# A change to a kernel

A Trainium2 kernel in raw Bass. Each change is traced through the code before it is run; then its result is given, and at the end why.

## The inputs

From the reference program:

~~~python
D_MODEL = 1024
BATCH = 1
SEQ = 256
DEPTH = 2
CHUNK = 64
N_MIXERS = 2
HEAD_SIZE = 64
N_HEADS = D_MODEL // HEAD_SIZE
D_FF = 4 * D_MODEL
CONV_WIDTH = 3
D_DECAY_LORA = 64
D_AAA_LORA = 64
D_MV_LORA = 32
D_GATE_LORA = 160
N_CONV_LAYERS = (DEPTH + 1) // 2
N_RWKV_LAYERS = DEPTH // 2
N_VRES = max(N_RWKV_LAYERS - 1, 0)
N_MOD = 6
NORM_EPS = 1e-6
GN_EPS = 64e-5
Q_BLOCK = 128
HEAD_DIM = 64
A_HEADS = D_MODEL // HEAD_DIM
A_KV_HEADS = 4
IDX_HEADS = 8
IDX_DIM = 64
TOPK_MAX = 256
B_HEADS = D_MODEL // HEAD_DIM
D_FF_2 = 4 * D_MODEL
ROPE_THETA = 10000.0
EPS = 1e-6
N_A = DEPTH // 2
N_B = DEPTH - N_A
A_Q = A_HEADS * HEAD_DIM
A_KV = A_KV_HEADS * HEAD_DIM
A_QI = IDX_HEADS * IDX_DIM
A_IN = A_Q + 2 * A_KV + A_QI + IDX_DIM + IDX_HEADS
A_SPLITS = [A_Q, A_Q + A_KV, A_Q + 2 * A_KV, A_Q + 2 * A_KV + A_QI, A_Q + 2 * A_KV + A_QI + IDX_DIM]
B_QK = B_HEADS * HEAD_DIM
B_KV_IN = 2 * B_QK + B_HEADS
_drawn_inputs = setup_inputs
def setup_inputs(seed=0):
    out = dict(first_inputs(seed))
    for name, value in second_inputs(seed + 1).items():
        if name != "x":
            out[name + "_2"] = value
    return out
def setup_inputs(seed=0):
    import zlib
    import numpy as np
    out = dict(_drawn_inputs(seed))
    spreads = {}
    factors = {'rw_w1': 6.603,
     'rw_w2': 5.769,
     'rw_a0': 2.797,
     'rw_a1': 3.127,
     'rw_a2': 2.884,
     'rw_ln_w': 2.964,
     'rw_ln_b': 4.306,
     'g_kv_2': 29.45,
     'g_attn_b_2': 28.976,
     'g_mlp_2': 4.816,
     'g_final_2': 30.468}
    for name, (base, spread) in spreads.items():
        noise = np.random.default_rng([zlib.crc32(name.encode()), seed]).standard_normal(out[name].shape)
        drawn = base * np.exp(spread * noise) if base else spread * noise
        out[name] = __import__('jax').numpy.asarray(drawn.astype(out[name].dtype))
    for name, factor in factors.items():
        out[name] = (out[name] * factor).astype(out[name].dtype)
    return out
~~~

## The kernel

This version passes the check below. Parts that the changes do not touch are left out, as marked.

~~~python
import itertools
from contextlib import ExitStack
import concourse.bass as bass
import numpy as np
from concourse import mybir
ALU = mybir.AluOpType
ACT = mybir.ActivationFunctionType
F32 = mybir.dt.float32
F32R = mybir.dt.float32r
AX_X = mybir.AxisListType.X
P = 128
SEQ = 256
# ... lines 13 to 17 left out
HD = 64
HEADS = D // HD
PAIRS = HEADS // 2
SLOTS = PAIRS // 2
CHUNK = 64
CHUNKS = SEQ // CHUNK
UC = 256
# ... lines 25 to 29 left out
DECAY = float(np.exp(-0.5))
# ... lines 31 to 34 left out
VEC_ADA_B, VEC_NORM_G, VEC_CONV_W, VEC_MU = 0, 96, 128, 152
VEC_W0, VEC_A0, VEC_KK, VEC_KA, VEC_RK, VEC_LNW, VEC_LNB = 200, 208, 216, 224, 232, 240, 248
VEC_C, VEC_FINAL, VEC_GA, VEC_GKV, VEC_GB, VEC_GMLP, VEC_GFIN = 256, 264, 272, 280, 288, 296, 312
N_VEC = 320
# ... lines 39 to 45 stand in the diff
for _part in CONST_PARTS:
    _at = CONST_AT[-1]
    for _name, _n in _part:
        CONST_COLS[_name] = (_at, _at + _n)
# ... lines 50 to 52 left out
def constant_table():
    t = np.zeros((P, N_CONST), np.float32)
    def put(name, a):
        lo, hi = CONST_COLS[name]
        t[:, lo:hi] = np.asarray(a, np.float32).reshape(P, hi - lo)
    i = np.arange(P)
    same_head = (i[:, None] // HD) == (i[None, :] // HD)
    put("ident", np.eye(P))
    put("mean", np.full((P, P), 1.0 / D))
    put("ones", np.ones((P, P)))
    put("head_ones", same_head)
    put("head_mean", same_head / HD)
    rot = np.zeros((P, P))
    for m in range(P):
        d = m % HD
# ... lines 68 to 75 stand in the diff
    pos = np.arange(SEQ)
    put("resets", np.broadcast_to(pos % CHUNK != 0, (P, SEQ)))
    inv = np.float32(1.0) / (np.float32(10000.0) ** (np.arange(0, HD, 2, dtype=np.float32) / np.float32(HD)))
    ang = inv.astype(np.float32)[:, None] * pos.astype(np.float32)[None, :]
    put("cos", np.tile(np.cos(ang), (4, 1)))
    put("sin", np.tile(np.sin(ang), (4, 1)))
    tok = np.arange(QT)[None, :, None] * P + i[:, None, None]
    packed = lambda a: np.concatenate([a[:, 0, 0:P], a[:, 1, :]], 1)
    put("admit", packed(np.where(pos[None, None, :] < (tok // CHUNK + 1) * CHUNK, 0.0, NEG)))
    put("causal", packed(np.where(pos[None, None, :] <= tok, 0.0, NEG)))
    return t
def build(nc, A, out):
    with ExitStack() as ctx:
        sems = {}
        def sem(name):
            if name not in sems:
                sems[name] = ctx.enter_context(nc.semaphore(name))
            return sems[name]
# ... lines 94 to 101 left out
        def new(name, shape, dt=F32):
            return at(name, shape, here(4 * int(np.prod(shape[1:]))), dt)
# ... lines 104 to 116 left out
        z_hi, z_lo = (at(n, FM, o, F32R) for n, o in zip(("z_hi", "z_lo"), act_off[2:]))
# ... lines 118 to 126 left out
        const = [at(f"const{i}", [P, n], o) for i, (n, o) in enumerate(zip(part_cols, const_off))]
# ... lines 128 to 135 left out
        rstd = new("rstd", [P, 3, SEQ])
        c_rep = new("c_rep", [P, KT, 32])
        def c_(name):
            lo, hi = CONST_COLS[name]
# ... lines 140 to 146 stand in the diff
        KEYS = (P, SEQ)
        QUERY = (slice(0, P), slice(P, PACK))
        HALF = D // 2
# ... lines 150 to 189 left out
        PACKED = [P, 2, CHUNKS, CHUNK]
        DOUBLE = [P, 2, CHUNKS, 2 * CHUNK]
        next_at = [0, 0]
        def pair_new(name, shape, dt=F32):
            off = act_off[0] + next_at[0]
            next_at[0] += 4 * int(np.prod(shape[1:]))
            assert next_at[0] <= 4 * FMB
            return at(name, shape, off)
        def scratch_new(name, shape):
            off = scr_off + next_at[1]
            next_at[1] += 4 * int(np.prod(shape[1:]))
            assert next_at[1] <= 26 * 1024
            return at(name, shape, off)
        v_tok, inv_t, bk_tok = [], [], []
        for i in range(2):
            v_tok.append(pair_new(f"v_tok{i}", PACKED))
            inv_t.append(pair_new(f"inv_t{i}", PACKED))
            bk_tok.append(pair_new(f"bk_tok{i}", [P, 2, 2, CHUNKS, CHUNK]))
        nb_t, nk_t = ([pair_new(f"{n}{i}", DOUBLE) for i in range(2)] for n in ("nb_t", "nk_t"))
        ar = [scratch_new("ar0", DOUBLE)]
        b_fm, k_fm = (scratch_new(n, PACKED) for n in ("b_fm", "k_fm"))
# ... lines 211 to 217 stand in the diff
        t1 = at("t1", PACKED, rstd_off)
        y_wkv, g_wkv = tmp, sq
        q_fm = at("q_fm", FM, r_off[0])
# ... lines 221 to 249 left out
        acc_first = ctx.enter_context(nc.psum_tensor("acc_first", [P, 2, 2, SEQ], F32))
        acc = [acc_first[:, i, :, :] for i in range(2)] + [ctx.enter_context(nc.psum_tensor(f"acc{i}", [P, 2, SEQ], F32)) for i in (2, 3)]
        gram_first = acc_first[:, :, :, :].rearrange("p m a s -> p m (a s)").rearrange("p m (c q) -> p m c q", c=CHUNKS)
        un_pair = ctx.enter_context(nc.psum_tensor("un", [P, 2, 2, SEQ], F32))
        side_pair = ctx.enter_context(nc.psum_tensor("side", [P, 2, 2, SEQ], F32))
        un = [un_pair[:, i, :, :] for i in range(2)]
        stat_ps, misc = side_pair[:, 0, :, :], side_pair[:, 1, :, :]
# ... lines 257 to 260 left out
        GROUP_PE = {**{s: {("t1", 3, 1): ("bonus", s - 2), ("dx", 3, 1): ("var", s - 2)} for s in (2, 3)},
                    4: {0: ("bonus", 2), 2: ("var", 2), 7: ("bonus", 3)}}
        GROUP_ACT = {**{s: {("t1", 2, 0): (("square", s - 2),), ("t1", 4, 0): (("shift", s - 2),),
                            ("t1", 4, 1): (("ln", s - 2), ("exp", s - 2), ("square_root", s - 2))} for s in (2, 3)},
# ... lines 265 to 278 left out
        def cols(w, c0, n=UC, r0=0):
# ... lines 280 to 345 left out
        inv_of = [inv_t[2], inv_t[0], inv_t[1], at("inv_t3", PACKED, r_off[4] + 6 * 1024)]
# ... lines 347 to 397 left out
        def raw_tile(t):
            return (acc[0], acc[1], stat_ps, misc)[t][:, 0, :] if t < 4 else acc[2 + t % 2][:, (t - 4) // 2, :]
        def turned_tile(t):
            return acc[t % 4][:, t // 4, :]
        ADA_SETS = 12
        ADA_PIECES = 4
# ... lines 404 to 423 left out
        WEIGHED_AT = dict(zip((0, 1, 2, 3, 4, 5, 6, 7, 18, 19, 20, 21, 22, 23, 24, 26, 27, 28, 29, 30, 31, 32, 33, 34, 35, 36, 37, 38), [k for k in ADA_LOADS if is_weighed(k)]))
# ... lines 425 to 438 left out
        def ada_sums(s):
            return un[0] if s in (1, LAST_SET) else misc
        def ada_turns(s):
            return un[0][:, 0, :] if s == LAST_SET else stat_ps[:, s % 2, :]
        WKV_LEVELS = range(1, 6)
        wkv_prepare = [("vt", 0, 0), ("t1", 1, 0), ("t1", 1, 1), ("gk", 0, 0), ("dx", 1, 0), ("tok", 0, 0), ("dx", 1, 1),
                       ("t1", 2, 0), ("tok", 0, 1), ("t1", 2, 1), ("dx", 2, 0), ("nk", 0, 0), ("dx", 2, 1)]
        for j in (3, 4):
            wkv_prepare += [("t1", j, 0), ("t1", j, 1), ("dx", j, 0), ("dx", j, 1)]
# ... lines 448 to 454 stand in the diff
            return m.rearrange("p (b two s) -> p b two s", two=2, s=1 << j)
        def early(m, j):
            return joined(m, j)[:, :, 0, :]
        def late(m, j):
            return joined(m, j)[:, :, 1, :]
        def wkv_steps(slot):
            if slot == 0:
                yield from ((step, 0, j, q) for step, j, q in (NEXT_GRAM, NEXT_START, NEXT_NB))
            if slot == SLOTS:
                yield from ((step, slot - 1, j, q) for step, j, q in wkv_chain)
                return
            for n, (step, j, q) in enumerate(wkv_prepare + LAST_STEPS[min(slot, 1)]):
                of_next = step in ("gb", "start", "nb")
                if slot + of_next < SLOTS:
                    yield step, slot + of_next, j, q
                if slot:
                    yield from ((step, slot - 1, c, 0) for (step, c, _), after in zip(wkv_chain, WKV_CHAIN_AFTER) if after == n)
        def step_key(slot, n, step, j, q):
            return n if slot == SLOTS else (step, j, q)
        HEAD = (slice(0, HD), slice(HD, P))
        def pair_banks(b, p):
            if b == 0 and p == 1:
                return acc[2], acc[3]
            return (acc[0], acc[1]) if p < (PAIRS_BESIDE if b else A_BESIDE) else (un[0], un[1])
        four_banks = (acc[3], acc[2], acc[3], un[0])
        def two_pairs(b, at_=0):
            return flat(b)[:, at_:at_ + P].rearrange("p (q s) -> p q s", q=2)
        def half_bank(b, at_):
            return flat(b)[:, 2 * P * at_:2 * P * (at_ + 1)].rearrange("p (c q) -> p c q", c=CHUNKS)
# ... lines 484 to 490 left out
        def _(sp):
            def load_unit(u):
                if u >= NSTAGE:
                    sp.wait_ge(lo_made, 2 * (u - NSTAGE + 1))
                if u == BESIDE_SLOT[0] + NSTAGE:
                    sp.wait_ge(sem("y_done"), CHUNKS)
                if u == BESIDE_SLOT[1] + NSTAGE:
                    sp.wait_ge(sem("y_done"), CHUNKS * 3)
# ... lines 499 to 519 left out
            for u in range(NU):
                if u == U_MLP[0] + 8:
                    sp.dma_start(const[1][:], A["const_table"][:, CONST_AT[1]:CONST_AT[2]]).then_inc(sem("const_mid_in"), 16)
                    sp.wait_ge(sem("x_ready"), x_done(N_MLP0))
                    for (lo, hi, _), name in zip(LORA_COLS, ("rw_w1", "rw_a1", "rw_g1")):
# ... lines 525 to 540 left out
                if u == U_F:
                    sp.wait_ge(sem("x_ready"), x_done(N_MLP2))
                    sp.dma_start(b_f[:], A["b_f_2"].unsqueeze(0).to_broadcast([P // HEADS, HEADS])).then_inc(bf_loaded, 16)
# ... lines 544 to 563 left out
            sem(n) for n in ("lora1_scaled", "lora1_done", "lora1_out", "lora1_turned", "lora2_done", "lora2_out"))
        xx_ready, mix_ready, mix_hi, mix_lo = (sem(n) for n in ("xx_ready", "mix_ready", "mix_hi", "mix_lo"))
        ka_mixed, kk0_ready, kksq_ready, ss_done, ss_ready, ss_root = (sem(n) for n in ("ka_mixed", "kk0_ready", "kksq_ready", "ss_done", "ss_ready", "ss_root"))
        cum_ready, exp_ready, built = (sem(n) for n in ("cum_ready", "exp_ready", "built"))
# ... lines 568 to 574 stand in the diff
        rk_ready, ycsq_ready, gn_var_done, gv_root, bonus_done, bonus_ready, bonus_shifted, bonus_gated, weighed, scaled, group_done, last_done = (
            sem(n) for n in ("rk_ready", "ycsq_ready", "gn_var_done", "gv_root", "bonus_done", "bonus_ready", "bonus_shifted",
                             "bonus_gated", "weighed", "scaled", "group_done", "last_done"))
        rot_done, rope_done, ki_copied, cos_done, kdup_ready = (sem(n) for n in ("rot_done", "rope_done", "ki_copied", "cos_done", "kdup_ready"))
# ... lines 579 to 586 left out
        def _(pool):
            G = nc.gpsimd
            chain = sem("pool_chain")
            count = [0]
            def link(ins):
                count[0] += 1
                ins.then_inc(chain, 1)
                pool.wait_ge(chain, count[0])
            pool.wait_ge(sem("lora1_loaded"), 16 * 3)
            pool.wait_ge(ada_summed, len(WEIGHED_SETS))
            for lo, hi, which in LORA_COLS:
                mu = vecT[:, VEC_MU + 8 * which:VEC_MU + 8 * which + 8].unsqueeze(2).to_broadcast([P, KT, hi - lo])
                G.tensor_tensor(lora1_mu[:, :, lo:hi], lora1[:, :, lo:hi], mu, ALU.mult).then_inc(lora1_scaled, 1)
            for m in range(KT):
                pool.wait_ge(mix_hi, m + 1)
                G.tensor_tensor(h_lo[:, m, :], mixf[:, m % 4, :], h_hi[:, m, :].bitcast(F32), ALU.subtract).then_inc(mix_lo, 1)
# ... lines 603 to 606 left out
            def build_bk(s):
                pool.wait_ge(sem("rw_ready"), s + 1)
                pool.wait_ge(sem("exp_ready"), 2 * s + 2)
                pool.wait_ge(tok_done, s)
                pool.wait_ge(gk_done, s)
                t = slice(2 * s, 2 * s + 2)
                G.tensor_tensor(b_fm[:].rearrange("p q c s -> p (q c s)"), rw_a[:, t, :].rearrange("p q s -> p (q s)"),
                                w_inv[:].rearrange("p q s -> p (q s)"), ALU.mult)
                G.tensor_tensor(k_fm[:].rearrange("p q c s -> p (q c s)"), rw_k[:, t, :].rearrange("p q s -> p (q s)"),
                                w_inv[:].rearrange("p q s -> p (q s)"), ALU.mult)
            def build_ar(s):
                if s == 2:
                    pool.wait_ge(lo_made, 2 * (BESIDE_SLOT[1] + 1))
                if s == 3:
                    pool.wait_ge(y_done, CHUNKS)
                t = slice(2 * s, 2 * s + 2)
                m, nkk, wc = packed(ar[SLOT_AR[s]][:]), in_chunks(rw_kk[:, t, :]), in_chunks(w_cum[:])
                G.tensor_copy(m[:, :, 0:1], nkk[:, :, 0:1])
                G.tensor_tensor(m[:, :, 1:CHUNK], nkk[:, :, 1:CHUNK], wc[:, :, 0:CHUNK - 1], ALU.mult)
                link(G.tensor_tensor(m[:, :, CHUNK:2 * CHUNK], in_chunks(rw_r[:, t, :]), wc, ALU.mult))
                G.engine_nop().then_inc(built, 1)
# ... lines 628 to 637 stand in the diff
                pool.wait_ge(y_out, CHUNKS * (j + 1))
                t = slice(*GN_GROUPS[j])
                G.tensor_tensor(rw_k[:, t, :], y_wkv[:, t, :], rw_k[:, t, :], ALU.mult).then_inc(weighed, 1)
            def group_gate(j):
                pool.wait_ge(bonus_shifted, j + 1)
                t = slice(*GN_GROUPS[j])
                G.tensor_tensor(rw_v[:, t, :], rw_v[:, t, :], g_wkv[:, t, :], ALU.mult).then_inc(bonus_gated, 1)
            def group_add(j):
                pool.wait_ge(scaled, j + 1)
                pool.wait_ge(bonus_gated, j + 1)
                t = slice(*GN_GROUPS[j])
# ... lines 649 to 674 stand in the diff
            group_add(2)
            group_weigh(3)
            pool.wait_ge(const_b_in, 16)
            pool.wait_ge(tables_made, 1)
            for r in range(N_ROPE):
# ... lines 680 to 683 left out
                G.tensor_tensor(rope_c[:, 0:n, :], rope_in[r % 2][:, 0:n, :], cos_root.unsqueeze(1).to_broadcast([P, n, SEQ]), ALU.mult)\
                    .then_inc(sem("cos_done"), 1)
                if r in (ROPE_K, ROPE_Q, ROPE_Q + 1):
# ... lines 687 to 689 left out
                    for s in range(2):
                        pool.wait_ge(hi_made, 2 * u + s + 1)
                        for kt in range(KT // 2 * s, KT // 2 * (s + 1)):
                            ins = G.tensor_tensor(w_lo[u % 2][:, kt, :], stage[u % NSTAGE][:, kt, :], w_hi[u % 2][:, kt, :].bitcast(F32), ALU.subtract)
                        ins.then_inc(lo_made, 1)
            pool.wait_ge(sem("cumk_ready"), 8)
            for p in range(PAIRS):
                if p >= 2:
                    pool.wait_ge(logits_read, PAIRS + p - 1)
                for qt in range(QT):
                    ins = G.tensor_tensor(pair_bias[p % 2][:, :, QUERY[qt]], causal[:, QUERY[qt]].unsqueeze(1).to_broadcast([P, 2, KEYS[qt]]),
# ... lines 701 to 703 left out
        def _(act):
            A_ = nc.scalar.activation
            def split_half(u, s):
# ... lines 707 to 714 left out
                if u == U_F:
                    A_(four_of(w_hi[u % 2], half), four_times(stage[u % NSTAGE], half), ACT.Copy).then_inc(hi_made, 1)
                    return
                A_(w_hi[u % 2][:, half, 0:n], stage[u % NSTAGE][:, half, 0:n], ACT.Copy).then_inc(hi_made, 1)
# ... lines 719 to 723 left out
            def link(ins):
                count[0] += 1
                ins.then_inc(chain, 1)
                act.wait_ge(chain, count[0])
# ... lines 728 to 746 left out
            def scale_high(n, a):
                if n in TURNED:
                    act.wait_ge(rms_ready, QT * n + a + 1)
                    A_(x_piece(xs_of(n), a, 1), x_piece(x, a, 1), ACT.Copy, scale=rms[:, a:a + 1]).then_inc(xs_high_made, 1)
# ... lines 751 to 788 left out
            def tiles_high(n, tiles, dst, gain_):
                for t in tiles:
# ... lines 791 to 795 left out
                    A_(dst[:, t, :], raw_tile(t), ACT.Copy, scale=gain_[:, t:t + 1]).then_inc(h_hi_made, 1)
# ... lines 797 to 824 left out
            def norm_split(n, gain_, shift, later=None, between=None):
                base = H_BASE[n]
                for t in range(KT):
# ... lines 828 to 835 left out
                    A_(h_hi[:, t, :], tmp[:, t, :], ACT.Copy).then_inc(h_hi_made, 1)
                if later is not None:
                    split(later)
            def row_copy(r, low, high):
                act.wait_ge(row_done, r + 1)
                A_(gate_rows[r][:, 0:HALF], flat(low), ACT.Copy)
                A_(gate_rows[r][:, HALF:D], flat(high), ACT.Copy).then_inc(row_out, 1)
            def z_split(zc, j):
                act.wait_ge(zf_ready, zf_count(zc))
                A_(z_hi[:, 2 * j:2 * j + 2, :], zf[zc % 2][:], ACT.Copy).then_inc(z_hi_made, 1)
            def evac(u, v, dst, scale=1.0):
                act.wait_ge(unit_done, u + 1)
                A_(dst, un[v % 2][:], ACT.Copy, scale=scale).then_inc(un_free, 1)
            def mlp(m, n_next, gain_next=None):
                u, v, zc = U_MLP[m], V_MLP[m], Z_MLP[m]
                for g in range(GROUPS):
                    for j in range(UPD):
# ... lines 853 to 856 left out
                        else:
                            act.wait_ge(unit_done, uu + 1)
                            A_(up_sum[j % 2][:], up_pair[j % 2][:, :, 1, :], ACT.Copy).then_inc(low_copied, 1)
# ... lines 860 to 886 left out
            def copy_set(i):
# ... lines 888 to 896 left out
                A_(ada_row[i % 2][:], ada_sums(i)[:, i % 2, :], ACT.Copy).then_inc(ada_copied, 1)
# ... lines 898 to 919 left out
            def mix_split(m):
                act.wait_ge(mix_ready, m + 1)
                A_(mix_dst[m // KT][:, m % KT, :], mixf[:, m % 4, :], ACT.Copy).then_inc(mix_hi, 1)
# ... lines 923 to 929 left out
            def wkv_build(s):
                if s:
                    act.wait_ge(built, s)
# ... lines 933 to 935 left out
            def lora1_outs():
                act.wait_ge(lora1_done, 1)
                A_(lora_tok[:, :, 0:RD], side_row[:, :, 0:RD], ACT.Tanh).then_inc(lora1_out, 1)
                A_(lora_tok[:, :, RD:P], side_row[:, :, RD:P], ACT.Copy).then_inc(lora1_out, 1)
                A_(lora_tok[:, :, P:2 * P], side_row[:, :, P:2 * P], ACT.Sigmoid).then_inc(lora1_out, 1)
                A_(lora_tok[:, :, 2 * P:3 * P].rearrange("p a (g c) -> p a g c", g=4),
                   side_row[:, :, 2 * P:P + RG].unsqueeze(2).to_broadcast([P, QT, 4, RG - P]), ACT.Sigmoid).then_inc(lora1_out, 1)
            def lora1_turned_out():
                act.wait_ge(lora1_turned, 1)
                A_(lora_h[:, 0:2, :], stat_ps[:, :, :], ACT.Copy).then_inc(lora1_out, 1)
                A_(lora_h[:, 2, :], misc[:, 0, :], ACT.Copy).then_inc(lora1_out, 1)
            def lora2_outs(half):
                for n in range(4):
# ... lines 949 to 951 left out
                    A_(rw_a[:, t, :], acc[n // 2][:, n % 2, :], ACT.Sigmoid, bias=vecT[:, VEC_A0 + t:VEC_A0 + t + 1]).then_inc(lora2_out, 1)
                    A_(rw_c[:, t, :], acc[2 + n // 2][:, n % 2, :], ACT.Sigmoid, bias=vecT[:, VEC_W0 + t:VEC_W0 + t + 1]).then_inc(lora2_out, 1)
# ... lines 954 to 991 left out
            for k in range(4):
                act.wait_ge(lora2_done, 4 + k + 1)
                A_(g_wkv[:, 2 * k:2 * k + 2, :], acc[k][:], ACT.Copy).then_inc(lora2_out, 1)
# ... lines 995 to 998 left out
            A_(end_of[:, 0, :, :], chunk_ends[:, 0, :, :], ACT.Exp, scale=-DECAY).then_inc(chain_input, 1)
            for rows, to in zip(HEAD, HEAD[::-1]):
                A_(end_of[to, 1, :, :], chunk_ends[rows, 1, :, :], ACT.Exp, scale=-DECAY).then_inc(chain_input, 1)
            def cross_operands(s, half):
                if half == 0:
                    act.wait_ge(built, s + 1)
                    if s == 0:
                        act.wait_ge(lo_made, 2 * (BESIDE_SLOT[1] + 1))
                    if s >= 2:
                        act.wait_ge(y_done, CHUNKS * (s - 1))
                A_(ar_crossed[s][HEAD[1 - half]], ar[SLOT_AR[s]][HEAD[half], 1, :, :], ACT.Copy).then_inc(chain_input, 1)
            def value_evac(j, bank):
                act.wait_ge(unit_done, U_RWV + j + 1)
                act.wait_ge(sem("rw_ready"), 2)
                A_(rw_v[:, 2 * j:2 * j + 2, :], bank[:], ACT.Copy).then_inc(un_free, 1)
            def beside_steps(slot, n):
                if slot == 0:
# ... lines 1016 to 1020 left out
                    if n == ("t1", 5, 1):
                        value_evac(3, misc)
                if (slot, n) in SPLIT_HIGH:
                    split_half(U_RWO + (slot > 0), SPLIT_HIGH[slot, n])
                if slot < SLOTS and n in CROSSED_AT[min(slot, 1)]:
                    cross_operands(slot, CROSSED_AT[min(slot, 1)].index(n))
            def rw_split(j):
# ... lines 1028 to 1031 left out
                act.wait_ge(y_done, CHUNKS * (SLOTS - 1 if j < 2 else SLOTS))
                A_(z_hi[:, 2 * j:2 * j + 2, :], rw_k[:, 2 * j:2 * j + 2, :], ACT.Copy).then_inc(z_hi_made, 1)
            def group_step(step, j):
                t = slice(*GN_GROUPS[j])
                if step == "high":
                    rw_split(j)
                elif step == "square":
                    act.wait_ge(y_out, CHUNKS * (j + 1))
                    A_(rw_kk[:, t, :], y_wkv[:, t, :], ACT.Square).then_inc(ycsq_ready, 1)
                elif step == "ln":
                    act.wait_ge(gn_var_done, j + 1)
                    link(A_(rw_kk[:, t, :], gn_bank[:, :, :], ACT.Ln, bias=eps_group))
                elif step == "exp":
                    link(A_(rw_kk[:, t, :], rw_kk[:, t, :], ACT.Exp, scale=-0.5))
                elif step == "square_root":
                    A_(rw_r[:, t, :], rw_kk[:, t, :], ACT.Square).then_inc(gv_root, 1)
                else:
                    act.wait_ge(bonus_ready, j + 1)
# ... lines 1050 to 1055 stand in the diff
                    if step == "vt":
                        act.wait_ge(v_done, s + 1)
                        act.wait_ge(lo_made, 2 * (BESIDE_SLOT[0] + 1))
                        for m in range(2):
                            A_(v_tok[SLOT_SET[s]][:, m, :, :], half_bank(un[m], 1), ACT.Copy).then_inc(tok_out, 1)
                    elif step == "tok":
# ... lines 1062 to 1069 stand in the diff
                    elif step == "rhs":
                        act.wait_ge(rhs_done, CHUNKS * s + j + 1)
                        A_(wkv_rhs[:], two_pairs(stat_ps), ACT.Copy).then_inc(rhs_out, 1)
                    elif step == "u":
                        if 0 < j < CHUNKS - 1:
                            act.wait_ge(state_ready, (CHUNKS - 1) * s + j)
                            for m in range(2):
                                ins = A_(state_kept[:, m, :], state[(j - 1) % 2][:, m, :], ACT.Copy, scale=w_end[:, 2 * s + m, j:j + 1])
# ... lines 1078 to 1083 stand in the diff
            group_step("square", 3)
            split_half(U_RWO + 2, 0)
            split_half(U_RWO + 2, 1)
            group_step("ln", 3)
# ... lines 1088 to 1092 left out
            row_copy(2, stat_ps, misc)
            last_splits(U_RWO, N_MLP1)
            norm_split(N_MLP1, gain[:, 3, :], mods[1][:, 24:32], U_MLP[1] + 1)
            row_copy(3, stat_ps, misc)
# ... lines 1097 to 1106 left out
            def pair_scale(b, p):
                act.wait_ge(sum_ready, b + p + 1)
                for o in range(2):
                    m = pair_probs[p % 2][:, o, QUERY[0]]
                    ins = A_(m, m, ACT.Copy, scale=pair_stat[p % 2][:, 2, 0, o:o + 1])
                ins.then_inc(p0_ready, 1)
            def pair_turned_out(b, p):
# ... lines 1114 to 1116 left out
                for o in range(2):
                    ins = A_(pair_turned[:, o, :, :], flat((stat_ps, misc)[o])[:, 0:3 * P].rearrange("p (c q) -> p c q", c=3), ACT.Copy)
                ins.then_inc(pt_out, 1)
            def four_high(b, j):
                act.wait_ge(pv_done, b + 2 * j + 2)
                A_(z_hi[:, 2 * j:2 * j + 2, :], four_banks[j][:], ACT.Copy).then_inc(z_hi_made, 1)
            def rope_load(u, v, r, n, scale=1.0):
# ... lines 1124 to 1126 left out
                A_(rope_in[r % 2][:, 0:n, :], un[v % 2][:, 0:n, :], ACT.Copy, scale=scale).then_inc(un_free, 1)
            rope_load(U_KI, V_A, ROPE_KI, 1)
            split(U_KI + 2)
            for j in range(2):
                rope_load(U_QI + j, V_A + 1 + j, ROPE_QI + j, 2)
                if j == 1:
                    act.wait_ge(rope_done, ROPE_KI + 1)
                    A_(ki_fm[HD:P, 0, :], ki_fm[0:HD, 0, :], ACT.Copy).then_inc(ki_copied, 1)
                split(U_QI + j + 2)
            rope_load(U_KA, V_A + 3, ROPE_K, 2)
            def score_relus(qt):
                act.wait_ge(score_done, qt + 1)
                for n in range(IDX_HEADS // 2):
# ... lines 1140 to 1142 left out
                    A_(score_r[n % 2][:, :, 0:KEYS[qt]], acc[n][:, :, 0:KEYS[qt]], ACT.Relu).then_inc(score_relu, 1)
# ... lines 1144 to 1158 left out
            for o, src in enumerate(HEAD):
                for to in HEAD:
                    A_(by_tile[to, :, o, :], kA_fm[src, :, :], ACT.Copy).then_inc(kdup_ready, 1)
# ... lines 1162 to 1194 left out
            A_(root_row, flat(acc[0])[:, 0:SEQ], ACT.Copy).then_inc(root_row_out, 1)
# ... lines 1196 to 1208 left out
            for m in range(1, B_BESIDE - 1):
                split(U_F + m + 2)
                if m in (3, 4):
                    for r in range(4):
                        act.wait_ge(f_bcast, m - 2)
                        A_(cum_k[:, 8 * (m - 3) + 2 * r:8 * (m - 3) + 2 * r + 2, :], acc[r][:], ACT.Copy).then_inc(cumk_ready, 1)
# ... lines 1215 to 1241 left out
        def _(dve):
# ... lines 1243 to 1245 left out
            def link(ins):
                count[0] += 1
                ins.then_inc(chain, 1)
                dve.wait_ge(chain, count[0])
# ... lines 1250 to 1477 left out
            V.tensor_copy(c_rep[:], c_silu.unsqueeze(2).to_broadcast([P, KT, 32])).then_inc(rep_ready, 1)
# ... lines 1479 to 1489 left out
            def weigh(slot):
# ... lines 1491 to 1494 left out
                to = ada_sum[n // ADA_PIECES % 2]
                dve.wait_ge(ada_landed[ada_slot(k) - ADA_ONCE], 16 * ada_landing(k))
                for t in range(2):
                    rows, by = ada_buf[ada_slot(k)][:, t, :], c_silu[:, 2 * q + t:2 * q + t + 1]
                    if q == 0 and t == 0:
                        if n >= 2 * ADA_PIECES:
                            dve.wait_ge(ada_summed, n // ADA_PIECES - 1)
                        V.tensor_scalar(to[:], rows, by, None, ALU.mult).then_inc(ada_weighed, 1)
                    else:
                        dve.wait_ge(ada_weighed, 2 * n + t)
                        V.scalar_tensor_tensor(out=to[:], in0=rows, scalar=by, in1=to[:], op0=ALU.mult, op1=ALU.add).then_inc(ada_weighed, 1)
# ... lines 1506 to 1596 left out
            for j in range(8):
# ... lines 1598 to 1612 left out
                        ins = V.tensor_tensor_scan(rw_c[:, t, :], c_("resets"), rw_c[:, t, :], 0.0, ALU.mult, ALU.add)
                    ins.then_inc(cum_ready, 1)
                if j == 6:
                    for k in range(4):
                        dve.wait_ge(ss_done, k + 1)
                        V.tensor_scalar(tmp[:, 2 * k:2 * k + 2, :], acc[k][:], 1e-24, None, ALU.max).then_inc(ss_ready, 1)
# ... lines 1619 to 1627 left out
            V.tensor_tensor(first_ar[:, :, 1:CHUNK], nkk[:, :, 1:CHUNK], wc[:, :, 0:CHUNK - 1], ALU.mult)
            link(V.tensor_tensor(first_ar[:, :, CHUNK:2 * CHUNK], by_chunk(rw_r[:, 0:2, :]), wc, ALU.mult))
            V.engine_nop().then_inc(built, 1)
# ... lines 1631 to 1633 left out
            def beside_steps(slot, n):
                if slot == 0 and n == ("vt", 0, 0):
                    split(U_RWV + 3)
                    mixer_inputs(2)
                    dve.wait_ge(chain_input, 3)
# ... lines 1639 to 1644 left out
            bc4 = lambda m, n: m.unsqueeze(1).to_broadcast([P, n, m.shape[-1]])
            in_line = lambda m: m.rearrange("p c s -> p (c s)")
            in_pairs = lambda m: m.unsqueeze(1).unsqueeze(1).to_broadcast([P, 2, CHUNKS, m.shape[-1]])
            def rw_split(j):
                dve.wait_ge(z_hi_made, Z_RW + j + 1)
                t = slice(2 * j, 2 * j + 2)
                V.tensor_tensor(z_lo[:, t, :], rw_k[:, t, :], z_hi[:, t, :].bitcast(F32), ALU.subtract).then_inc(z_lo_made, 1)
            def group_step(step, j):
                t = slice(*GN_GROUPS[j])
# ... lines 1654 to 1656 left out
                elif step == "bonus":
                    dve.wait_ge(bonus_done, j + 1)
                    V.tensor_tensor(rw_v[:, t, :], bonus_bank[:, :, :], rw_v[:, t, :], ALU.mult).then_inc(bonus_ready, 1)
                elif step == "add_eps":
                    dve.wait_ge(gv_root, j + 1)
                    V.scalar_tensor_tensor(out=s, in0=gn_bank[:, :, :], scalar=GN_EPS, in1=rw_r[:, t, :], op0=ALU.add, op1=ALU.mult).then_inc(eps_added, 1)
                elif step == "root":
                    dve.wait_ge(eps_added, j + 1)
                    link(V.scalar_tensor_tensor(out=s, in0=s, scalar=-3.0, in1=r, op0=ALU.add, op1=ALU.mult))
# ... lines 1666 to 1696 stand in the diff
                        ins = V.tensor_tensor(x_, late(flat(acc[2 + q])[:, 2 * P:4 * P], j), x_, ALU.add)
                        if j < WKV_LEVELS[-1]:
                            link(ins)
                            ins = V.transpose(in_line(xn), in_line(xt))
                        ins.then_inc(inv_ready, 1)
                    elif step == "sy":
                        c = j
                        if c < CHUNKS - 1:
# ... lines 1705 to 1708 left out
                            for m in range(2):
                                last, new_s = w_end[:, 2 * s + m, c:c + 1], two_pairs(misc)[:, m, :]
                                if c == 0:
                                    ins = V.tensor_scalar(state[0][:, m, :], new_s, last, None, ALU.mult)
                                else:
# ... lines 1714 to 1723 stand in the diff
            split_half(U_RWO + 2, 0)
            split_half(U_RWO + 2, 1)
            group_step("add_eps", 3)
# ... lines 1727 to 1738 left out
            def rope(r, n, dst, bank=misc):
                dve.wait_ge(rot_done, r + 1)
                link(V.tensor_tensor(dst, bank[:, 0:n, :], bc4(sin_root, n), ALU.mult))
# ... lines 1742 to 1804 left out
            V.tensor_tensor(cos_root, c_("cos"), flat(acc[0])[:, 0:SEQ], ALU.mult).then_inc(tables_made, 1)
# ... lines 1806 to 1907 left out
        def _(pe):
# ... lines 1909 to 2172 left out
            for j in range(10):
# ... lines 2174 to 2190 left out
                if j == 8:
# ... lines 2192 to 2195 left out
                    for t in (0, 2, 4, 6, 1, 3, 5, 7):
                        rows = slice(32 * (t // 2), 32 * (t // 2) + 32)
# ... lines 2198 to 2231 left out
            def output_rows(count):
                for u, a, i in itertools.islice(rwo_rows, count):
                    wide_unit(U_RWO + u, 2 * u, rwo_ready, blocks=range(a, a + 1), rows=range(i, i + 1))
            def by_head(out_, lhs, rhs, start=True, stop=True, cross=False):
                for rows, to in zip(HEAD, HEAD[::-1] if cross else HEAD):
                    ins = MM(out_[to], lhs[rows], rhs[rows], start=start, stop=stop, skip_group_check=True)
                return ins
            def last_of_y(i, c):
                for m in range(2):
                    ins = by_head(two_pairs(misc, P)[:, m, :], wkv_u[:, m, :], nb_t[i][:, m, c, CHUNK:2 * CHUNK], start=False)
                ins.then_inc(y_done, 1)
            for slot in range(SLOTS + 1):
                for n, (step, s, j, q) in enumerate(wkv_steps(slot)):
                    i, k_, r_ = s % 2, SLOT_SET[s], SLOT_AR[s]
                    n = step_key(slot, n, step, j, q)
                    xt, xn = inv_of[s][:, q, :, :], inv_x[:, q, :, :]
                    if step == "gb":
                        pe.wait_ge(built, s + 1)
                        pe.wait_ge(const_mid_in, 16)
                        if s:
                            pe.wait_ge(masked, 2 * s)
                        for c in range(CHUNKS):
                            for m in range(2):
                                ins = by_head(gram_first[:, m, c, :], b_fm[:, m, c, :], ar[r_][:, m, c, :], cross=m == 1)
                        ins.then_inc(g_done, 1)
                    elif step == "vt":
                        pe.wait_ge(tok_out, 4 * s)
                        if s == SLOTS - 1:
# ... lines 2260 to 2262 left out
                        for c in range(CHUNKS):
                            for m in range(2):
                                ins = by_head(half_bank(un[m], 1)[:, c, :], v[:, m, c, :], eye_centered, cross=m == 1)
                        ins.then_inc(v_done, 1)
                    elif step == "gk":
                        pe.wait_ge(masked, 2 * s + 1)
                        for c in range(CHUNKS):
                            for m in range(2):
                                ins = by_head(gram_first[:, m, c, :], k_fm[:, m, c, :], ar[r_][:, m, c, :], cross=m == 1)
                        ins.then_inc(gk_done, 1)
                    elif step == "tok":
                        if q == 0:
                            pe.wait_ge(tok_out, 4 * s + 2)
                        for c in range(CHUNKS):
                            for m in range(2):
                                ins = by_head(half_bank(un[m], q)[:, c, :], (b_fm, k_fm)[q][:, m, c, :], eye, cross=m == 1)
                        if q:
                            ins.then_inc(tok_done, 1)
# ... lines 2281 to 2293 stand in the diff
                        for c in range(CHUNKS):
                            ins = by_head(late(half_bank(acc[2 + q], 1)[:, c, :], j), t1[:, q, c, :], late(xt[:, c, :], j))
                        ins.then_inc(dx_done, 1)
                    elif step in ("rhs", "u", "sy"):
# ... lines 2298 to 2300 left out
                        rhs_, u_, s_, y_ = two_pairs(stat_ps), two_pairs(stat_ps, P), two_pairs(misc), two_pairs(misc, P)
                        if step == "rhs":
                            if c == 0:
                                pe.wait_ge(inv_ready, 10 * s + 10)
                                pe.wait_ge(tok_out, 4 * s + 4)
                                pe.wait_ge(masked, 2 * s + 2)
                                pe.wait_ge(un_free, freed(V_RKV + 11))
                            for m in range(2):
                                ins = by_head(rhs_[:, m, :], nk_t[i][:, m, c, 0:CHUNK], v_tok[k_][:, m, c, :], start=(m == 0), stop=(c == 0))
                            if c:
                                pe.wait_ge(state_ready, (CHUNKS - 1) * s + c)
                                if c == 1:
                                    pe.wait_ge(chain_input, 3 + 2 * s + 2)
                                for m in range(2):
                                    ins = by_head(rhs_[:, m, :], ar_of[m][:, 0:CHUNK], before[:, m, :], start=False)
# ... lines 2316 to 2318 left out
                        elif step == "u":
                            pe.wait_ge(rhs_out, k + 1)
                            for m in range(2):
                                ins = by_head(u_[:, m, :], inv_of[s][:, m, c, :], wkv_rhs[:, m, :])
                            ins.then_inc(u_done, 1)
                        else:
                            if k:
                                pe.wait_ge(y_out, k)
                            if c < CHUNKS - 1:
                                for m in range(2):
                                    by_head(s_[:, m, :], bk_tok[k_][:, m, 1, c, :], v_tok[k_][:, m, c, :], start=(m == 0), stop=False)
                            for m in range(2):
                                by_head(y_[:, m, :], v_tok[k_][:, m, c, :], nk_t[i][:, m, c, CHUNK:2 * CHUNK],
                                        start=(m == 0 and c == CHUNKS - 1), stop=False)
                                if c:
                                    by_head(y_[:, m, :], before[:, m, :], ar_of[m][:, CHUNK:2 * CHUNK], start=False, stop=False)
                            pe.wait_ge(u_out, k + 1)
                            if c < CHUNKS - 1:
                                for m in range(2):
                                    ins = by_head(s_[:, m, :], bk_tok[k_][:, m, 0, c, :], wkv_u[:, m, :], start=False)
# ... lines 2339 to 2360 left out
            def rot(r, n, v):
# ... lines 2362 to 2364 left out
                MM(misc[:, 0:n, :], rot_w, rope_in[r % 2][:, 0:n, :], start=True, stop=True).then_inc(rot_done, 1)
# ... lines 2366 to 2504 left out
            def forget_rows(n):
                for m in range(2):
                    for g in range(4):
                        rows, head = slice(32 * g, 32 * g + HEADS), 32 * g + 8 * n + 2 * g + m
# ... lines 2509 to 2588 left out
~~~

## The check

Each version is built for the chip and then run in the instruction-level simulator with its race detector on. The run must end, and the outputs must be finite and agree with the reference within bounds. A version can fail by a data race, a semaphore race, a deadlock, NaN or inf, wrong values, a read of memory that it has not written, or a refusal by the build. The simulator fills memory that was never written with NaN and refuses most reads of bytes that still belong to an earlier tile.

## Change 1, to the kernel above

~~~diff
--- before.py
+++ after.py
@@ -39,7 +39,7 @@
 VECTORS = ("ada_b", "norm_g", "conv_w", "rw_mu", "rw_w0", "rw_a0", "rw_k_k", "rw_k_a", "rw_r_k", "rw_ln_w", "rw_ln_b",
            "c", "final_g", "g_attn_a_2", "g_kv_2", "g_attn_b_2", "g_mlp_2", "g_final_2")
 CONST_PARTS = ((("ident", P), ("mean", P), ("ones", P), ("rot", P)),
-               (("head_ones", P), ("head_mean", P), ("level_t", 6 * CHUNK), ("masks", 2 * CHUNK), ("eye", CHUNK), ("resets", SEQ),
+               (("head_ones", P), ("head_mean", P), ("level_first", CHUNK), ("level_of", 5 * CHUNK), ("masks", 2 * CHUNK), ("eye", CHUNK), ("resets", SEQ),
                 ("eye_centered", CHUNK)),
                (("cos", SEQ), ("sin", SEQ), ("admit", P + SEQ), ("causal", P + SEQ)))
 CONST_COLS, CONST_AT = {}, [0]
@@ -68,8 +68,9 @@
         rot[m + HD // 2 if d < HD // 2 else m - HD // 2, m] = -1.0 if d < HD // 2 else 1.0
     put("rot", rot)
     s, q = i[:, None] % CHUNK, np.arange(CHUNK)[None, :]
-    levels = [(s >> (j + 1) == q >> (j + 1)) & ((q >> j) & 1 == 1) & ((s >> j) & 1 == 0) for j in range(6)]
-    put("level_t", np.stack(levels, 1))
+    paired = lambda early, late, j: (early >> (j + 1) == late >> (j + 1)) & ((late >> j) & 1 == 1) & ((early >> j) & 1 == 0)
+    put("level_first", paired(s, q, 0))
+    put("level_of", np.stack([paired(q, s, j) for j in range(1, 6)], 1))
     put("masks", np.concatenate([s < q, s <= q], 1))
     put("eye", s == q)
     put("eye_centered", (s == q) - np.float32(1.0 / HD))
@@ -140,7 +141,7 @@
             i = max(i for i in range(3) if CONST_AT[i] <= lo)
             return const[i][:, lo - CONST_AT[i]:hi - CONST_AT[i]]
         ident, mean_w, ones_w, head_ones, head_mean, rot_w = (c_(n) for n in ("ident", "mean", "ones", "head_ones", "head_mean", "rot"))
-        level_t = c_("level_t").rearrange("p (j q) -> p j q", j=6)
+        level_first, level_of = c_("level_first"), c_("level_of").rearrange("p (j q) -> p j q", j=5)
         eye, eye_centered = c_("eye"), c_("eye_centered")
         admit, causal = c_("admit"), c_("causal")
         PACK = P + SEQ
@@ -211,7 +212,6 @@
         w_cum, w_inv = (scratch_new(n, [P, 2, SEQ]) for n in ("w_cum", "w_inv"))
         inv_x = scratch_new("inv_x", PACKED)
         ar.append(scratch_new("ar1", DOUBLE))
-        n_m = [scratch_new(f"n_m{i}", PACKED) for i in range(2)]
         state = [scratch_new(f"state{i}", [P, 2, HD]) for i in range(2)]
         state_kept, wkv_rhs, wkv_u = (scratch_new(n, [P, 2, HD]) for n in ("state_kept", "wkv_rhs", "wkv_u"))
         w_end = scratch_new("w_end", [P, PAIRS, CHUNKS])
@@ -448,7 +448,7 @@
         LAST_LEVEL = [("t1", 5, 0), ("t1", 5, 1), ("dx", 5, 0), ("dx", 5, 1)]
         NEXT_GRAM, NEXT_START, NEXT_NB = ("gb", 0, 0), ("start", 0, 0), ("nb", 0, 0)
         LAST_STEPS = ([*LAST_LEVEL, NEXT_GRAM, NEXT_START, NEXT_NB],
-                      [NEXT_GRAM, *LAST_LEVEL[0:2], NEXT_START, *LAST_LEVEL[2:4], NEXT_NB])
+                      [NEXT_GRAM, *LAST_LEVEL[0:2], NEXT_START, NEXT_NB, *LAST_LEVEL[2:4]])
         WKV_CHAIN_AFTER = (0, 2, 3, 6, 8, 10, 12, 14, 16, 18, 20, 23)
         wkv_chain = [(step, c, 0) for c in range(CHUNKS) for step in ("rhs", "u", "sy")]
         def joined(m, j):
@@ -568,7 +568,7 @@
         g_done, v_done, gk_done, tok_done, tok_out, inv_ready, masked, chain_input = (
             sem(n) for n in ("g_done", "v_done", "gk_done", "tok_done", "tok_out", "inv_ready", "masked", "chain_input"))
         start_ready = sem("start_ready")
-        nm_ready, t1_done, t1_out, dx_done = (sem(n) for n in ("nm_ready", "t1_done", "t1_out", "dx_done"))
+        t1_done, t1_out, dx_done = (sem(n) for n in ("t1_done", "t1_out", "dx_done"))
         rhs_done, rhs_out, u_done, u_out, y_done, y_out, s_done, state_ready = (
             sem(n) for n in ("rhs_done", "rhs_out", "u_done", "u_out", "y_done", "y_out", "s_done", "state_ready"))
         kept_ready, eps_added = (sem(n) for n in ("kept_ready", "eps_added"))
@@ -628,10 +628,13 @@
             def gate_products(s):
                 t = slice(2 * s, 2 * s + 2)
                 spread = lambda vec: vecT[:, vec + 2 * s:vec + 2 * s + 2].unsqueeze(2).to_broadcast([P, 2, SEQ])
+                pool.wait_ge(built, s + 1)
+                pool.wait_ge(chain_input, 3)
                 link(G.tensor_tensor(rw_c[:, t, :], rw_r[:, t, :], rw_k[:, t, :], ALU.mult))
                 G.tensor_tensor(rw_c[:, t, :], rw_c[:, t, :], spread(VEC_RK), ALU.mult).then_inc(rk_ready, 1)
                 if s == 0:
                     pool.wait_ge(lora2_out, 20)
+                    pool.wait_ge(built, 1)
                 G.tensor_tensor(rw_k[:, t, :], g_wkv[:, t, :], spread(VEC_LNW), ALU.mult).then_inc(sem("gate_weighed"), 1)
             def group_weigh(j):
                 pool.wait_ge(sem("gate_weighed"), j + 1)
@@ -649,26 +652,15 @@
                 G.tensor_tensor(rw_k[:, t, :], rw_k[:, t, :], rw_v[:, t, :], ALU.add).then_inc(group_done, 1)
             pool.wait_ge(const_mid_in, 16)
             for s in range(SLOTS):
-                for j in WKV_LEVELS[1:]:
-                    for q in range(2):
-                        if j == 2:
-                            pool.wait_ge(masked, 2 * s + 1)
-                        else:
-                            pool.wait_ge(t1_done, 10 * s + 2 * (j - 3) + q + 1)
-                        G.tensor_tensor(n_m[(j - 1) % 2][:, q, :, :], nb_t[s % 2][:, q, :, 0:CHUNK],
-                                        level_t[:, j, :].unsqueeze(1).to_broadcast([P, CHUNKS, CHUNK]), ALU.mult).then_inc(nm_ready, 1)
-                    if j == (2 if s else 4) and s + 1 < SLOTS:
-                        build_bk(s + 1)
-                    if j == (3 if s else 5) and s + 1 < SLOTS:
-                        build_ar(s + 1)
-                    if j == 4 and s >= 2:
-                        group_weigh(s - 2)
-                    if j == 4 and s >= 3:
-                        group_add(s - 3)
+                if s + 1 < SLOTS:
+                    build_bk(s + 1)
+                    build_ar(s + 1)
+                if s >= 2:
+                    group_weigh(s - 2)
                 gate_products(s)
                 if s >= 2:
                     group_gate(s - 2)
-            group_add(1)
+                    group_add(s - 2)
             group_weigh(2)
             group_gate(2)
             group_gate(3)
@@ -1050,6 +1042,13 @@
                     for t in (2 * j, 2 * j + 1):
                         ins = A_(rw_v[:, t, :], rw_v[:, t, :], ACT.Identity, bias=vecT[:, VEC_LNB + t:VEC_LNB + t + 1])
                     ins.then_inc(bonus_shifted, 1)
+            def keep_y(s, c):
+                act.wait_ge(y_done, CHUNKS * s + c + 1)
+                cols = slice(CHUNK * c, CHUNK * (c + 1))
+                A_(y_wkv[:, 2 * s, cols], two_pairs(misc, P)[:, 0, :], ACT.Copy)
+                for rows, to in zip(HEAD, HEAD[::-1]):
+                    ins = A_(y_wkv[to, 2 * s + 1, cols], two_pairs(misc, P)[rows, 1, :], ACT.Copy)
+                ins.then_inc(y_out, 1)
             for slot in range(SLOTS + 1):
                 for n, (step, s, j, q) in enumerate(wkv_steps(slot)):
                     n = step_key(slot, n, step, j, q)
@@ -1062,8 +1061,6 @@
                         if q == 1 and s + 1 < SLOTS:
                             wkv_build(s + 1)
                     elif step == "t1":
-                        act.wait_ge(t1_done, 10 * s + 2 * (j - 1) + q + 1)
-                        A_(t1[:, q, :, :], half_bank(acc[2 + q], 0), ACT.Copy).then_inc(t1_out, 1)
                         if j == 2:
                             act.wait_ge(tok_done, s + 1)
                             A_(bk_tok[SLOT_SET[s]][:, q, :, :, :].rearrange("p b c s -> p (b c s)"), flat(un[q]), ACT.Copy).then_inc(tok_out, 1)
@@ -1078,6 +1075,10 @@
                             ins.then_inc(kept_ready, 1)
                         act.wait_ge(u_done, CHUNKS * s + j + 1)
                         A_(wkv_u[:], two_pairs(stat_ps, P), ACT.Copy).then_inc(u_out, 1)
+                        if j:
+                            keep_y(s, j - 1)
+                    elif step == "sy" and j == CHUNKS - 1:
+                        keep_y(s, j)
                     beside_steps(slot, n)
                     for group in GROUP_ACT.get(slot, {}).get(n, ()):
                         group_step(*group)
@@ -1666,31 +1667,26 @@
                 else:
                     dve.wait_ge(weighed, j + 1)
                     V.scalar_tensor_tensor(out=rw_k[:, t, :], in0=rw_k[:, t, :], scalar=-0.5, in1=s, op0=ALU.mult, op1=ALU.mult).then_inc(scaled, 1)
-            def keep_y(s, c):
-                dve.wait_ge(y_done, CHUNKS * s + c + 1)
-                cols = slice(CHUNK * c, CHUNK * (c + 1))
-                V.tensor_copy(y_wkv[:, 2 * s, cols], two_pairs(misc, P)[:, 0, :])
-                for rows, to in zip(HEAD, HEAD[::-1]):
-                    ins = V.tensor_copy(y_wkv[to, 2 * s + 1, cols], two_pairs(misc, P)[rows, 1, :])
-                ins.then_inc(y_out, 1)
             for slot in range(SLOTS + 1):
                 for n, (step, s, j, q) in enumerate(wkv_steps(slot)):
                     n = step_key(slot, n, step, j, q)
                     xt, xn = inv_of[s][:, q, :, :], inv_x[:, q, :, :]
                     if step == "start":
                         dve.wait_ge(g_done, s + 1)
-                        link(V.tensor_tensor(inv_of[s][:], gram_first[:, :, :, 0:CHUNK], in_pairs(level_t[:, 0, :]), ALU.mult))
+                        link(V.tensor_tensor(inv_of[s][:], gram_first[:, :, :, 0:CHUNK], in_pairs(level_first), ALU.mult))
                         link(V.tensor_tensor(inv_of[s][:], inv_of[s][:], in_pairs(eye), ALU.add))
                         for m in range(2):
                             if s:
                                 dve.wait_ge(t1_done, 10 * s - 2 + m + 1)
-                            V.tensor_tensor(n_m[0][:, m, :, :], gram_first[:, m, :, 0:CHUNK], bc4(level_t[:, 1, :], CHUNKS), ALU.mult)
                             V.transpose(in_line(inv_x[:, m, :, :]), in_line(inv_of[s][:, m, :, :])).then_inc(start_ready, 1)
                     elif step == "nb":
                         V.tensor_tensor(nb_t[s % 2][:], gram_first, in_pairs(c_("masks")), ALU.mult).then_inc(masked, 1)
                     elif step == "nk":
                         dve.wait_ge(gk_done, s + 1)
                         V.tensor_tensor(nk_t[s % 2][:], gram_first, in_pairs(c_("masks")), ALU.mult).then_inc(masked, 1)
+                    elif step == "t1":
+                        dve.wait_ge(t1_done, 10 * s + 2 * (j - 1) + q + 1)
+                        V.tensor_tensor(t1[:, q, :, :], half_bank(acc[2 + q], 0), bc4(level_of[:, j - 1, :], CHUNKS), ALU.mult).then_inc(t1_out, 1)
                     elif step == "dx":
                         dve.wait_ge(dx_done, 10 * s + 2 * (j - 1) + q + 1)
                         x_ = late(in_line(xt), j)
@@ -1714,10 +1710,6 @@
                                     ins = V.scalar_tensor_tensor(out=state[c % 2][:, m, :], in0=new_s, scalar=last, in1=state_kept[:, m, :],
                                                                  op0=ALU.mult, op1=ALU.add)
                             ins.then_inc(state_ready, 1)
-                        else:
-                            keep_y(s, c)
-                    elif step == "u" and j:
-                        keep_y(s, j - 1)
                     beside_steps(slot, n)
                     for group in GROUP_DVE.get(slot, {}).get(n, ()):
                         group_step(*group)
@@ -2281,13 +2273,13 @@
                     elif step == "t1":
                         if j == 1:
                             pe.wait_ge(start_ready, 2 * s + q + 1)
+                            pe.wait_ge(masked, 2 * s + 1)
                             if s:
                                 pe.wait_ge(inv_ready, 10 * s - 2 + q + 1)
                         else:
                             pe.wait_ge(inv_ready, 10 * s + 2 * (j - 2) + q + 1)
-                            pe.wait_ge(nm_ready, 8 * s + 2 * (j - 2) + q + 1)
                         for c in range(CHUNKS):
-                            ins = by_head(half_bank(acc[2 + q], 0)[:, c, :], n_m[(j - 1) % 2][:, q, c, :], xn[:, c, :])
+                            ins = by_head(half_bank(acc[2 + q], 0)[:, c, :], nb_t[i][:, q, c, 0:CHUNK], xn[:, c, :])
                         ins.then_inc(t1_done, 1)
                     elif step == "dx":
                         pe.wait_ge(t1_out, 10 * s + 2 * (j - 1) + q + 1)
~~~

### Trace

1. Hunks in order.
- CONST_PARTS: `level_t` (6×64) becomes `level_first` (64) plus `level_of` (5×64), 384 columns either way.
- constant_table: new `paired` masks.
- Views `level_first` and `level_of`.
- `n_m` (two PACKED buffers) leaves scratch; `state0`, `state1`, `state_kept`, `wkv_rhs`, `wkv_u` and `w_end` move down 4 KiB.
- LAST_STEPS for slots ≥ 1: NEXT_NB moves ahead of dx 5.
- Semaphore `nm_ready` goes.
- Pool: gate_products gains waits on `built` and `chain_input`; the n_m loop goes and the builds and group steps are reordered.
- ACT: gains keep_y (misc → y_wkv, `y_out`) and loses the t1 copy.
- DVE: loses keep_y and n_m, and gains a masked t1 evacuation from acc[2+q].
- PE: t1 reads `nb_t[i]` directly, waiting on `masked`.

2. Is the algebra the same? The old product had lhs = nb·mask, so out[q,c] = Σ_s nb[s,q]·mask·X[s,c]. At level j, X is block diagonal with blocks of 2^j. The new product sums over all s and then masks out[q,c] with `paired(q, s, j)`: free index early, partition late. For c in an early half, X[s,c] is nonzero only for s in that same early half, which is exactly the old mask. The stack of [128,64] arrays on axis 1 gives [128,5,64], and `level_of[:, j - 1, :]` for j = 1..5 picks levels 1..5. `level_first` equals the old level 0. The values agree.

3. New DVE t1 operands: acc[2+q] in PSUM (one tensor input), the mask in SBUF, output fp32 in SBUF. `[P,4,64]` matches bc4 of `[P,64]`. Legal: only one PSUM tensor input.
Reuse of t1: DVE t1(j) waits for t1_done(j), which PE reaches after dx(j-1), the reader of t1[q]. PE t1(j) waits for inv_ready(j-1), after DVE's reads of that bank. dx waits for t1_out. Closed.

4. `masked` counts: nb(s) makes 2s+1 and nk(s) makes 2s+2, both on DVE. PE t1(1) waits for 2s+1. For s=0, nb is yielded before the prepare list; for s=1 it is made at the end of slot 0. It is always issued earlier, so there is no cycle.

5. keep_y on ACT. Step u with j=1 copies u, increments u_out, then waits for y_done 4s+1. PE sy(c) waits for `y_out, k` before it writes misc, so the copy of c-1 is over before PE writes misc again. DVE's read of s_ in misc comes after PE's s sums, themselves after that y_out wait, so ACT and DVE do not read misc together there. For c=3, keep_y waits for y_done 4s+4 after u_out has been given. The next slot's sy 0 again waits for y_out. Square and group_weigh wait for y_out. No cycle, and the readers are covered.

6. Pool. s=0: build_bk(1) needs tok_done 1 and gk_done 1, which cover the PE reads of b_fm and k_fm. build_ar(1) gives built 2. gate_products(0) needs built 1 and chain_input 3, both given before or around slot 0. s=2: build_ar(3) waits for y_done 4. group_weigh(0) waits for y_out 4, and group_add(0) for scaled 1, which needs weighed 1, already issued by Pool. s=3 has no build behind group_add(0), and gate_products(3) comes before group_add(1). Nothing in the printed lines forms a cycle. GROUP_DVE is left out, so the exact slot of `scaled` is not visible.

7. Scratch: 4 KiB fewer, so the assert holds. state and w_end now lie at 18 KiB into the area, where n_m was. Earlier users of those bytes are in left-out lines and remain undecided.

8. The moved nb. Count for slot ≥ 1: wkv_prepare has 13 + 8 = 21 entries, n = 0..20. Then gb 21, t1(5,0) 22, t1(5,1) 23, start 24, nb 25, dx(5,0) 26, dx(5,1) 27. WKV_CHAIN_AFTER ends in 23, so the previous slot's sy c=3 follows t1(5,1) at 23.
In slot 1, nb is for s=2 and writes `nb_t[s % 2][:]` = nb_t[0]. The chain is slot 0's, with i=0. Its last product is last_of_y: `nb_t[i][:, m, c, CHUNK:2 * CHUNK]`, c=3, also nb_t[0]. It needs wkv_u of c=3, and sy waits for `u_out, k + 1`, so it cannot stand before the sy step. What keeps DVE's write behind this PE read?

9. Printed waits on DVE up to nb(2). t1(5,1) waits for t1_done 20, which PE gives before sy 3. start(2) waits for g_done 3, from gb at n=21, also before sy 3. start's `t1_done, 10 * s - 2 + m + 1` with s=2 is 19 and 20, the same level-5 products. nb itself has no wait. The Trainium skill's tensor engine page says matmuls start and complete in program order, so t1_done 20 proves nothing about a later matmul.

10. What ordered it before? Two things. DVE's sy c=3 ran keep_y, with `dve.wait_ge(y_done, CHUNKS * s + c + 1)` = 4, given by that very last_of_y. nb also stood after dx(5,1), whose dx_done comes later on PE than sy 3. The change removes both: keep_y is on ACT and nb precedes dx. In DVE's sy branch c=3 now does nothing.

11. Could another path close it? ACT waits for y_done 4 in keep_y after its t1(5,1) step. DVE would need a wait on something ACT or Pool issues after that, between n=23 and nb. Pool's build_ar(3) waits for y_done 4, but nothing printed makes nb(2) wait for built 4. DVE beside_steps (1639 to 1644) and GROUP_DVE are left out in part and could hold such a wait. No printed line does. Slot 2 repeats the hazard with nb(3) on nb_t[1] and slot 1's chain, y_done 8.

12. Would timing hide it? start runs two linked full-size operations and two transposes before nb, so the read would often be over first. PE's sy 3 must still wait for u_out and y_out from ACT, now with more copies in its queue, so the margin is not an ordering. A detector that demands order reports it regardless.

13. Weighing. Masks, counts, PSUM banks and Pool order hold. The fault that stands is DVE's write of nb_t for the slot after next against PE's last y product, unordered in slots 1 and 2. The forecast is a data race on nb_t, the remaining doubt being a wait in left-out DVE lines.

Verdict before the run: it fails with a data race (chance of passing: 24 in 100).

### Result

The version failed with a data race.

~~~text
RaceCondition: Single-core race (core 0)
WRITE(nb_t0_133) without proper synchronization with prior op READ(nb_t0_133) which is PE instruction #3354, but this WRITE is only synchronized with PE instructions through #3345.
Prior Instruction I-9624 :  PE Matmult wait:S[u_out]>=4 out=[dt.float32@side_set+640:[[1024, 64], [1, 64]]] in=[dt.float32@nb_t0_133_set+448:[[1024, 64], [1, 64]], dt.float32@wkv_u_148_set:[[128, 64], [1, 64]]] start_tensor_calc=False stop_tensor_calc=True tile_size=(64, 64) tile_position=(0, 0) 
Current Instruction I-4168 : DVE TensorTensor out=[dt.float32@nb_t0_133_set:[[1024, 128], [1, 1024]]] in=[dt.float32@acc_first_set:[[1024, 128], [1, 1024]], dt.float32@const1_64_set+640:[[1152, 128], [0, 2], [0, 4], [1, 128]]] op=AluOpType.mult  update:S[masked]++1
~~~

## Trying a fix

Steps 8 to 10 found it. Offset 448 is 3·128+64, m=0, and `u_out>=4` marks slot 0's `last_of_y`, PE #3354; DVE's nb(2) is ordered only through #3345. DVE must wait for y_done 4, and nb(3) for 8; nk already follows through `gk_done`.

~~~diff
--- before.py
+++ after.py
@@ -1681,4 +1681,6 @@
                             V.transpose(in_line(inv_x[:, m, :, :]), in_line(inv_of[s][:, m, :, :])).then_inc(start_ready, 1)
                     elif step == "nb":
+                        if s >= 2:
+                            dve.wait_ge(y_done, CHUNKS * (s - 1))
                         V.tensor_tensor(nb_t[s % 2][:], gram_first, in_pairs(c_("masks")), ALU.mult).then_inc(masked, 1)
                     elif step == "nk":
~~~

The wait counts every y product of slot s-2, the last reader of that `nb_t` buffer. PE issues sy 3 before dx(5,0), and its inputs come from ACT and from earlier DVE steps, so the wait closes no cycle in the printed lines. The early nb stays. The remaining risk is a second race in slots 2 to 4, among the reordered Pool group steps or the left-out DVE lines. Chance of passing: 70 in 100.

The patched version passed the check.

The passing run confirms that the race on `nb_t` is gone and that no later fault shows; it was not run on a chip. The patch cures the fault. The cycle argument before the run left out Pool: it builds the `ar` tiles of slots 1 and later, but PE has already waited for them with `built` in gb, so they add no cycle in the printed lines. It gives up the overlap of nb(2) and nb(3) with the previous chain's last y products. Moving NEXT_NB back behind dx 5 would also order the write, but takes back a hunk. No hunk was tested alone.

## Why change 1 failed

A write into a reused buffer must be ordered after the completion of the last read of its old contents, here the read from two slots back; a count given by an earlier matmul does not show that. Before the change, both `keep_y` on DVE and the place behind dx carried that order. The values on a chip could be wrong too: the Trainium skill's overview calls unsynchronized access by two engines a real hazard, and an early write would feed y the wrong slot's products.

The trace in hindsight. The forecast was right, with the real cause. Steps 8 to 10 decided it, and their counts hold on a recount.

Step 5 is incomplete. The `y_out` wait orders the DVE read only after the previous keep_y. The next keep_y is kept behind that read by PE's `state_ready` wait inside rhs. Steps 6, 7 and 11 rested partly on left-out lines. The failing run settles step 11 for nb(2): no hidden wait ordered it. The patched version's run clears Pool order and scratch as far as the check sees. No second fault was named.

To carry over. When an evacuation moves to another engine or a write moves earlier in a step list, list the waits the old place gave the writing engine. Then check each reused tile that it writes later against the last reader of the old contents; for a double buffer like this one, that reader is two slots back.
